# A change to a kernel

A Trainium2 kernel in Tile. Each change is traced through the code before it is run; then its result is given, and at the end why.

## The inputs

From the reference program:

~~~python
D_MODEL = 1024
BATCH = 1
SEQ = 256
DEPTH = 2
N_MIXERS = 2
N_POOL_LAYERS = (DEPTH + 1) // 2
N_MOBA_LAYERS = DEPTH // 2
POOL_WINDOWS = (2, 4, 8, 16)
N_POOL_GROUPS = len(POOL_WINDOWS)
POOL_GROUP = D_MODEL // N_POOL_GROUPS
HEAD_DIM = 64
N_HEADS = D_MODEL // HEAD_DIM
MOBA_BLOCK = 256
MOBA_TOPK = 3
Q_CHUNK = 128
NUM_BUCKETS = 32
MAX_DISTANCE = 1024
D_FF = 4 * D_MODEL
EPS = 1e-6
DEPTH_2 = 1
D_CONV = 1024
CONV_K = 31
D_RNN = 1280
LRU_HEADS = 16
LRU_BLOCK = D_RNN // LRU_HEADS
LRU_CONV_K = 4
LRU_C = 8.0
D_FF_2 = ((int(math.ceil(8 * D_MODEL / 3)) + 255) // 256) * 256
IN_SPLITS = (2 * D_CONV, D_RNN, D_RNN, D_MODEL, D_MODEL)
D_IN = sum(IN_SPLITS)
_drawn_inputs = setup_inputs
def setup_inputs(seed=0):
    out = dict(first_inputs(seed))
    for name, value in second_inputs(seed + 1).items():
        if name != "x":
            out[name + "_2"] = value
    return out
def setup_inputs(seed=0):
    import zlib
    import numpy as np
    out = dict(_drawn_inputs(seed))
    spreads = {}
    factors = {'norm_mix': 7.384,
     'norm_mlp': 3.835,
     'pool_scale': 3.608,
     'norm1_g_2': 4.959,
     'b_in_2': 3.388,
     'conv_dw_b_2': 12.495,
     'conv_ln_g_2': 142.965,
     'conv_ln_b_2': 132.477,
     'conv_b_out_2': 92.867,
     'lru_conv_b_2': 12.586,
     'lru_ba_2': 55.546,
     'lru_bx_2': 46.045,
     'norm2_g_2': 17.816,
     'norm_f_g_2': 23.239}
    for name, (base, spread) in spreads.items():
        noise = np.random.default_rng([zlib.crc32(name.encode()), seed]).standard_normal(out[name].shape)
        drawn = base * np.exp(spread * noise) if base else spread * noise
        out[name] = __import__('jax').numpy.asarray(drawn.astype(out[name].dtype))
    for name, factor in factors.items():
        out[name] = (out[name] * factor).astype(out[name].dtype)
    return out
~~~

## The kernel

This version passes the check below. Parts that the changes do not touch are left out, as marked.

~~~python
from contextlib import ExitStack
import numpy as np
import concourse.bass as bass
import concourse.tile as tile
from concourse import mybir
from concourse._compat import with_exitstack
F32 = mybir.dt.float32
F32R = mybir.dt.float32r
AF = mybir.ActivationFunctionType
ALU = mybir.AluOpType
AX = mybir.AxisListType
P = 128
S = 256
D = 1024
KD = 8
EPS = 1e-6
NH = 16
MASKED = -1e30
BUCKET_STARTS = [*range(16), 16, 21, 27, 35, 46, 59, 77, 99, 128, 166, 216]
RC = 10
DIAG = [(m, k) for b in (0, 5) for m in range(b, b + 5) for k in range(b, b + 5)
        if any(max(128 * m, 80 * h) < min(128 * m + 128, 80 * h + 80)
               and max(128 * k, 80 * h) < min(128 * k + 128, 80 * h + 80) for h in range(16))]
ND = len(DIAG)
SEAMS = [(slice(0, 32), slice(64, P)), (slice(0, 64), slice(96, P)), (slice(0, 32), slice(64, P)), (slice(0, 64), slice(96, P))]
VEC_PARTS = [
    ("b_mod0", 48), ("b_mod1", 48), ("norm_mix0", 8), ("norm_mix1", 8), ("norm_mlp0", 8), ("norm_mlp1", 8),
    ("pool_scale", 8), ("norm_final", 8), ("c", 8), ("norm1", 8), ("b_in", 52), ("conv_b", 8), ("ln_g", 8),
    ("ln_b", 8), ("conv_b_out", 8), ("lru_conv_b", 10), ("lru_conv_w", 40), ("lru_ba", 10), ("lru_bx", 10),
    ("lam", 10), ("norm2", 8), ("norm_f", 8), ("conv_w", 248),
]
VOFF = {}
_o = 0
for _n, _w in VEC_PARTS:
    VOFF[_n] = (_o, _w)
    _o += _w
NV = _o
NCST = 128 + 16 + 1
BG = (11, 15, 2, 10)
HP = 2000
EARLY_AT = (3, 4, 5, 5, 6, 7, 7, 8, 9, 9, 10, 11, 11, 12, 13, 13)
BIAS_AT = 8
OUT = (1, 2, 2, 3)
ND0 = 4
LOADS = "c0 c1 u0 c2 u1 c3 u2 s0 u3 s1 s2 s3"
PROG = "u0.0 u0.1 c2 r e u0.2 u1.0 u1.1 c3 u1.2 e u0.3 u1.3 s0 u2.0 e u2.1 u2.2 u2.3 s1 u3.0 e s2 u3.1 e u3.2 s3 u3.3 e"
SHARE0 = -1
WAIT = (8, 14)
SEQ = ("u4 u5 d0 d1 d2 d3 " + " ".join(f"u{u} d{u - 2}" for u in range(6, 16))).split()
RING = (0,)
NREL, NPOOL, RA, RB, N2, RF = 1, 4, 6, 14, 8, 2
SHARE = (1, 3, 1, 3, 3, 0)
class Stream:
    def __init__(self, tc, pools, raw_bufs, part_bufs, order_after):
        self.tc, self.nc, self.pools, self.order_after = tc, tc.nc, pools, order_after
        self.after, self.last, self.hold = (None, None), None, False
        self.order, self.raw, self.parts, self.at = [], {}, {}, {}
        self.raw_bufs, self.part_bufs = raw_bufs, part_bufs
        self.keep, self.kept, self.urgent = set(), {}, (8, 15)
        self.placed, self.ring = {}, 0
        self.loaded = self.split_next = 0
        self.pool_share = self.pool_next = 0
        self.halves = 0
    def add(self, key, src, kind="split", width=2048, placed=False):
        self.order.append((key, src, kind, width))
        if placed:
            self.placed[key] = None
    def _load(self):
        key, src, kind, width = self.order[self.loaded]
        if key in self.placed:
            t = self.placed[key](f"raw{self.loaded}")
        else:
            t = self.pools["raw"].tile([P, 2048], F32, tag="raw", name=f"raw{self.loaded}")
            self.at[key] = self.ring
            self.ring += 1
        self.nc.sync.dma_start(t[:, :width], src)
        self.raw[key] = t
        self.loaded += 1
    def _split(self):
        i = self.split_next
        self.split_next += 1
        key, src, kind, width = self.order[i]
        if kind != "split":
            return
        with self.tc.high_priority(HP if i in self.urgent else 0):
            self._split_unit(i, key)
    def _split_unit(self, i, key):
        raw = self.raw.pop(key)
        if key in self.keep:
            self.kept[key] = raw
        got = []
        for j in range(2):
            piece = raw[:, j * 1024:(j + 1) * 1024]
            hi = self.pools["hi"].tile([P, 1024], F32R, tag="hi", name=f"hi{i}_{j}")
            lo = self.pools["lo"].tile([P, 1024], F32R, tag="lo", name=f"lo{i}_{j}")
            i_hi = self.nc.scalar.copy(hi, piece)
            if i in self.urgent:
                self.last_urgent = (i_hi, i_hi)
            self.halves += 1
            e = self.nc.gpsimd if self.halves % 3 < self.pool_share or self.pool_next > 0 or (self.pool_share < 0 and j and i not in self.urgent) else self.nc.vector
            self.pool_next -= 1
            i_lo = e.tensor_sub(lo, piece, hi.bitcast(F32))
            for ins, other in zip((i_hi, i_lo), self.after):
                if other is not None and ins.ins.engine == other.ins.engine:
                    self.order_after(ins.ins, other.ins)
            self.last = (i_hi, i_lo)
            got.append((hi, lo))
        self.parts[key] = got
    def release(self, pool_next=0):
        if self.hold:
            self.hold = False
            self.pool_next = pool_next
            self.pump()
    def pump(self):
        more = True
        while more:
            more = False
            if self.loaded < len(self.order) and self._room(self.order[self.loaded][0]):
                self._load()
                more = True
            if not self.hold and self.split_next < self.loaded and (self.order[self.split_next][2] != "split"
                                                  or 2 * len(self.parts) + 2 <= self.part_bufs):
                self._split()
                more = True
    def _room(self, key):
        if key in self.placed:
            return self.placed[key] is not None
        held = [self.at[key] for have in (self.raw, self.kept) for key in have if key in self.at]
        return len(held) < self.raw_bufs
    def whole(self, key):
        return self.kept[key] if key in self.kept else self.raw[key]
    def drop(self, key):
        self.keep.discard(key)
        self.kept.pop(key, None)
        self.pump()
    def take(self, key):
        self.pump()
        if key in self.raw:
            return self.raw[key]
        got = self.parts[key]
        def block(j, n=1):
            hi, lo = got[j // 8]
            c = (j % 8) * P
            return hi[:, c:c + n * P], lo[:, c:c + n * P]
        return block
    def done(self, *keys):
        for key in keys:
            self.raw.pop(key, None)
            self.parts.pop(key, None)
        self.pump()
@with_exitstack
def blocks_kernel(ctx: ExitStack, tc: tile.TileContext, a: dict, out: bass.AP):
    nc = tc.nc
    V, A, T, G = nc.vector, nc.scalar, nc.tensor, nc.gpsimd
    NRAW, NPART = 5, 6
    const = ctx.enter_context(tc.tile_pool(name="const", bufs=1))
    raws = ctx.enter_context(tc.tile_pool(name="raws", bufs=NRAW))
    his = ctx.enter_context(tc.tile_pool(name="his", bufs=NPART))
    los = ctx.enter_context(tc.tile_pool(name="los", bufs=NPART))
    work = ctx.enter_context(tc.tile_pool(name="work", bufs=2))
    psum = ctx.enter_context(tc.tile_pool(name="psum", bufs=8, space=bass.MemoryType.PSUM))
    def bank(name):
        return psum.tile([P, 512], F32, tag="ps", name=name)
    vec = const.tile([P, NV], F32, name="vec")
    nc.sync.dma_start(vec, a["vec"])
    x = const.tile([P, KD, S], F32, name="x")
    nc.sync.dma_start(x, a["xT"])
    cst = const.tile([P, NCST], F32, name="cst")
    nc.sync.dma_start(cst, a["cst"])
    ident, pick = cst[:, :P], cst[:, P + 16:P + 17]
    ones = const.tile([P, P], F32, name="ones")
    V.memset(ones, 1.0)
    def col(name, j=0, n=1):
        o, w = VOFF[name]
        return vec[:, o + j:o + j + n]
    def order_after(ins, other):
        tc.add_manual_dep(ins, other.name, mybir.DependencyInfo(
            mybir.DependencyClass.NoSync, mybir.DependencyReason.DATA), reason="issue order")
    st = Stream(tc, {"raw": raws, "hi": his, "lo": los}, NRAW, NPART, order_after)
    background = []
    groups = [[], []]
    def grouped(ins):
        for other in groups[-2]:
            order_after(ins.ins, other.ins)
        groups[-1].append(ins)
    def next_group():
        groups.append([])
    def run_background(n):
        for _ in range(min(n, len(background))):
            background.pop(0)()
    last_mm, pinned = [None], [None]
    def pin(ins):
        if pinned[0] is not None:
            if pinned[0] is not True:
                order_after(ins.ins, pinned[0].ins)
            pinned[0] = ins
        return ins
    def in_place(ins):
        if last_mm[0] is not None:
            order_after(ins.ins, last_mm[0].ins)
    def mm3(ps, w, act, j, start, stop):
        wh, wl = w
        hi, lo = act
        pin(T.matmul(ps, wh, hi[:, j, :], start=start, stop=False, skip_group_check=True))
        pin(T.matmul(ps, wh, lo[:, j, :], start=False, stop=False, skip_group_check=True))
        last_mm[0] = pin(T.matmul(ps, wl, hi[:, j, :], start=False, stop=stop, skip_group_check=True))
    def unit_mm(key, ps, act, k_major=False, between=None, keep=False):
        block = st.take(key)
        order = [(m, k) for k in range(KD) for m in range(2)] if k_major else [(m, k) for m in range(2) for k in range(KD)]
        for n, (m, k) in enumerate(order):
            if between and n in between:
                between[n]()
            mm3(ps[:, m * S:(m + 1) * S], block(m * 8 + k), act, k, k == 0 and m == 0, k == 7)
        if not keep:
            st.done(key)
    def split_tiles(pool, n, name, tag="", bufs=1):
        hi = pool.tile([P, n, S], F32R, tag="act_hi" + tag, name=name + "_hi", bufs=bufs)
        lo = pool.tile([P, n, S], F32R, tag="act_lo" + tag, name=name + "_lo", bufs=bufs)
        return hi, lo
    class Outer:
        def __init__(self, keys, done, name):
            self.keys, self.done, self.i, self.name = keys, done, 0, name
            self.ps = None
        def start(self):
            if self.ps is None:
                self.ps = [bank(f"{self.name}{q}") for q in range(4)]
        def region(self, m):
            return self.ps[m % 4][:, (m // 4) * S:(m // 4 + 1) * S]
        def step(self, act, base):
            self.start()
            block = st.take(self.keys[self.i])
            for k in range(2):
                for m in range(8):
                    mm3(self.region(m), block(k * 8 + m), act, base + k, self.i == 0 and k == 0 and m < 4, False)
            st.done(self.keys[self.i])
            self.i += 1
        def last_two(self, acts, bases, between=None, hold=False):
# ... lines 238 to 241 left out
            for m in range(8):
                for q in range(2):
                    for k in range(2):
                        mm3(self.region(m), blocks[q](k * 8 + m), acts[q], bases[q] + k, False, q == 1 and k == 1)
                with tc.high_priority(HP), tc.issue_after(ahead[0].ins), tc.issue_after(ahead[1].ins):
                    self.done(m, self.region(m))
                if m == 1 and between:
                    between()
            st.done(*keys)
    class SumSq:
        def __init__(self, name):
            self.name, self.acc, self.count = name, None, 0
        def add(self, src, scale=1.0, behind=None):
            c = self.count
            self.count += 1
            with tc.high_priority(HP):
                sq = work.tile([P, S], F32, tag="sq", name=f"sq_{self.name}{c}", bufs=3)
                A.activation(sq, src, AF.Square, scale=scale)
                if c == 1:
                    self.acc = self.last
                elif c > 1:
                    acc = work.tile([P, S], F32, tag="sa", name=f"sa_{self.name}{c}")
                    ins = V.tensor_add(acc, self.acc, self.last)
                    if behind is not None:
                        order_after(ins.ins, behind.ins)
                    self.acc = acc
                self.last = sq
        def total(self, merged=True):
            with tc.high_priority(HP):
                self.ps = bank("ss_" + self.name)
                parts = [self.acc, self.last]
                if merged:
                    acc = work.tile([P, S], F32, tag="sa", name=f"sa_{self.name}8")
                    V.tensor_add(acc, self.acc, self.last)
                    parts = [acc]
                for s_ in parts:
                    for c in range(2):
                        in_place(pin(T.matmul(self.ps[:, c:c + 1], s_[:, c * P:(c + 1) * P], ones[:, :1],
                                              start=c == 0 and s_ is parts[0], stop=s_ is parts[-1],
                                              skip_group_check=True)))
        def inverse_root(self, eps=EPS):
            with tc.high_priority(HP):
                m = work.tile([P, 2], F32, tag="rs_m", name="rs_m" + self.name)
                V.tensor_scalar(m, self.ps[:, :2], 1.0 / D, eps, op0=ALU.mult, op1=ALU.add)
                w = work.tile([P, 2], F32, tag="rs_w", name="rs_w" + self.name)
                V.reciprocal(w, m)
                r = work.tile([P, 2], F32, tag="rs_r", name="rs_r" + self.name)
                root = A.activation(r, w, AF.Sqrt)
                st.after = (root, st.after[1])
            return r
    def spread(r, name, release=True):
        with tc.high_priority(HP):
            dg = work.tile([P, 2, P], F32, tag="dg", name="dg" + name)
            ps = bank("bc_" + name)
            for q in range(2):
                st.after = (st.after[0], V.tensor_scalar(dg[:, q, :], ident, r[:, q:q + 1], None, op0=ALU.mult))
                in_place(pin(T.matmul(ps[:, q * P:(q + 1) * P], ones, dg[:, q, :], start=q == 0, stop=True,
                                      skip_group_check=True)))
        if release:
            st.release()
        return ps[:, :S]
    SH1, SC1, G1, SH2, SC2, G2 = range(6)
    def add_mod(l, p, units=range(4)):
        for u in units:
            st.add(("mod", l, p, u), a["w_mod_rows"][l * 6 + p - 5, u], "mod")
    def add_quarter(q, *pieces):
        for p in pieces:
            st.add(("mod", 0, p, q), a["w_mod_cols"][p, q], "mod")
    def add_units(name, n, l=None):
        for u in range(n):
            st.add((name, u), a[name][u])
    st.keep = {("w_qk", 0), ("up1", 0), ("up1", 1)} | {("up0", u) for u in range(ND0)}
# ... lines 314 to 318 left out
    for load in LOADS.split():
        n = int(load[1:])
        if load[0] == "u":
            st.add(("up0", n), a["w_up"][0, n], placed=n not in RING)
        else:
            add_quarter(n, SC2 if load[0] == "c" else SH2)
    early = [(l, p, u) for l, p in ((0, G2), (1, SH1), (1, SC1), (1, SC2)) for u in range(4)]
    EARLY = {u: [] for u in range(18)}
# ... lines 327 to 367 left out
    ca = const.tile([P, KD, 32], F32, name="ca")
    csil = const.tile([P, KD], F32, name="csil")
    A.activation(csil, col("c", 0, 8), AF.Silu)
    V.tensor_copy(ca, csil.unsqueeze(2).broadcast_to((P, KD, 32)))
    modc = [const.tile([P, 48], F32, name=f"modc{l}") for l in range(2)]
    mod_ps, mod_acc = {}, {}
    rows = []
    def mod_quarter(p, q):
        w = st.take(("mod", 0, p, q))
        ps = bank(f"modq{p}{q}")
        for k in range(KD):
            g = slice(32 * (k % 4), 32 * (k % 4) + 32)
            pin(T.matmul(ps[g, :S], ca[:, k, :], w[:, k * S:(k + 1) * S], start=k < 4, stop=k >= 4,
                         skip_group_check=True))
        st.done(("mod", 0, p, q))
        with tc.high_priority(HP):
            row = rows[0].tile([P, S], F32, tag="mrow", name=f"modrow{p}{q}", bufs=2)
            A.copy(row, ps[:, :S])
        def end():
            with tc.high_priority(HP):
                pt = bank(f"modt{p}{q}")
                for h in range(2):
                    pin(T.matmul(pt[:, h:h + 1], row[:, h * P:(h + 1) * P], pick, start=h == 0, stop=True,
                                 skip_group_check=True))
                j = p * 8 + 2 * q
                V.tensor_tensor(modc[0][:, j:j + 2], pt[:, :2], col("b_mod0", j, 2), op=ALU.add)
        return end
    def mod_unit_v(pool, l, p, u):
        w = st.take(("mod", l, p, u))
        if u == 0:
            mod_acc[l, p] = pool.tile([P, 1024], F32, tag="kept", name=f"macc{l}{p}", bufs=2 if pool is mp0 else 1)
        acc = mod_acc[l, p]
        for k in range(2):
            c = csil[:, 2 * u + k:2 * u + k + 1]
            if u == 0 and k == 0:
                V.tensor_scalar(acc, w[:, :1024], c, None, op0=ALU.mult)
            else:
                V.scalar_tensor_tensor(acc, w[:, k * 1024:(k + 1) * 1024], c, acc, op0=ALU.mult, op1=ALU.add)
        st.done(("mod", l, p, u))
    def mod_sum_v(l, p):
        ps = mod_ps[l, p] = bank(f"mod{l}{p}")
        for q in range(4):
            T.matmul(ps[32 * q:32 * q + 32, :S], ones[:, :32], mod_acc[l, p][:, q * S:(q + 1) * S], start=True, stop=True,
                     skip_group_check=True)
    def mod_finish(l, p):
        row = work.tile([P, S], F32, tag="ht", name=f"modrow{l}{p}")
        V.tensor_copy(row, mod_ps[l, p][:, :S])
        pt = bank(f"modt{l}{p}")
        for h in range(2):
            T.transpose(pt[:, h * P:(h + 1) * P], row[:, h * P:(h + 1) * P], ident)
        V.tensor_tensor(
            modc[l][:, p * 8:(p + 1) * 8].rearrange("p (q h) -> p q h", h=2),
            pt[:, :S].rearrange("p (h q r) -> p q h r", h=2, q=4)[:, :, :, 0],
            col(f"b_mod{l}", p * 8, 8).rearrange("p (q h) -> p q h", h=2), op=ALU.add)
    def shift_bias(key, l, p, acc, ks=range(KD), first=True, last=True):
        w = st.whole(key).rearrange("p (m k c) -> p m k c", m=2, k=KD)
        for k in ks:
            if first and k == ks[0]:
                V.tensor_scalar(acc, w[:, :, k, :], mod_col(l, p, k), None, op0=ALU.mult)
            else:
                V.scalar_tensor_tensor(acc, w[:, :, k, :], mod_col(l, p, k), acc, op0=ALU.mult, op1=ALU.add)
        if last:
            st.drop(key)
    def shift_sum(acc, name):
        ps = bank("sb_" + name)
        for m in range(2):
            T.matmul(ps[:, m:m + 1], acc[:, m, :], ones[:, :1], start=m == 0, stop=True, skip_group_check=True)
        b = const.tile([P, 2], F32, name="sb_" + name)
        V.tensor_copy(b, ps[:, :2])
        return b
    def scale_split(dst, k, g):
        A.activation(dst[0][:, k, :], x[:, k, :], AF.Copy, scale=g[:, k:k + 1])
        return V.scalar_tensor_tensor(dst[1][:, k, :], x[:, k, :], g[:, k:k + 1], dst[0][:, k, :].bitcast(F32),
                                      op0=ALU.mult, op1=ALU.subtract)
    def lagged(m, ins, dst, g):
        for k in range(m - 1, m + (m == 7)):
            if k >= 0:
                order_after(scale_split(dst, k, g).ins, ins.ins)
    def scale_cols(name, l, p):
        g = const.tile([P, 8], F32, name=f"gs_{name}")
        V.scalar_tensor_tensor(g, modc[l][:, p * 8:(p + 1) * 8], 1.0, col(name, 0, 8), op0=ALU.add, op1=ALU.mult)
        return g
    def mod_col(l, p, j):
        return modc[l][:, p * 8 + j:p * 8 + j + 1]
    def scaled(dst, k, rs, g):
        with tc.high_priority(HP):
            V.scalar_tensor_tensor(dst, x[:, k, :], g[:, k:k + 1], rs, op0=ALU.mult, op1=ALU.mult)
    def shifted(act, k, t, l, p):
        with tc.high_priority(HP):
            A.activation(act[0][:, k, :], t, AF.Identity, bias=mod_col(l, p, k))
            V.scalar_tensor_tensor(act[1][:, k, :], t, mod_col(l, p, k), act[0][:, k, :].bitcast(F32), op0=ALU.add,
                                   op1=ALU.subtract)
    fb = ctx.enter_context(tc.tile_pool(name="fb", bufs=1))
    dram = ctx.enter_context(tc.tile_pool(name="scratch", bufs=1, space=bass.MemoryType.DRAM))
    pl = ExitStack()
    pp = pl.enter_context(tc.tile_pool(name="pp", bufs=1))
    rows.append(pp)
    ss = SumSq("a0")
    for k in range(KD):
        ss.add(x[:, k, :])
    ends = [mod_quarter(SH1, 0)]
    ss.total(False)
    ends.append(mod_quarter(SC1, 0))
    ends.pop(0)()
    rs0 = pp.tile([P, S], F32, name="rs0")
    V.tensor_copy(rs0, spread(ss.inverse_root(), "a0"))
    pooled = [pp.tile([P, KD, S], F32, name=f"pool_{n}") for n in ("x", "m")]
    def window_means(gi, wn):
        hp = pp.tile([P, 2, 16 + S], F32, tag="hp", name=f"hp{gi}", bufs=2)
        V.memset(hp[:, :, :16], 0.0)
        kk = slice(2 * gi, 2 * gi + 2)
        V.tensor_tensor(hp[:, :, 16:], x[:, kk, :], rs0.unsqueeze(1).broadcast_to((P, 2, S)), op=ALU.mult)
        A.copy(pooled[0][:, kk, :], hp[:, :, 16:])
        cur, lo_c, step = hp, 0, 1
        while step < wn:
            nx = pp.tile([P, 2, 16 + S], F32, tag="win", name=f"win{gi}_{step}", bufs=2)
            lo_c += step
            V.tensor_tensor(nx[:, :, lo_c:], cur[:, :, lo_c:], cur[:, :, lo_c - step:16 + S - step], op=ALU.add)
            cur, step = nx, 2 * step
        V.tensor_scalar(pooled[1][:, kk, :], cur[:, :, 16:], 1.0 / wn, None, op0=ALU.mult)
        for k in range(2):
            V.tensor_mul(pooled[1][:, 2 * gi + k, :wn], cur[:, k, 16:16 + wn], cst[:, P:P + wn])
    st.pool_share = SHARE0
    for gi, wn in enumerate((2, 4, 8, 16)):
        window_means(gi, wn)
    gq = const.tile([P, 3, 8], F32, name="gq")
    def quarter_factor(i, q, name, p):
        j = p * 8 + 2 * q
        V.scalar_tensor_tensor(gq[:, i, 2 * q:2 * q + 2], modc[0][:, j:j + 2], 1.0, col(name, 2 * q, 2), op0=ALU.add,
                               op1=ALU.mult)
    pool_hl = split_tiles(pp, 8, "pooled")
    def pool_inputs(q):
        quarter_factor(0, q, "norm_mix0", SC1)
        kk = slice(2 * q, 2 * q + 2)
        for k in (2 * q, 2 * q + 1):
            for t in pooled:
                i = A.activation(t[:, k, :], t[:, k, :], AF.Identity, scale=gq[:, 0, k:k + 1], bias=mod_col(0, SH1, k))
                if q == 3:
                    order_after(i.ins, st.last[0].ins)
        i = V.tensor_sub(pooled[1][:, kk, :], pooled[1][:, kk, :], pooled[0][:, kk, :])
        if q == 3:
            order_after(i.ins, st.last[1].ins)
        A.copy(pool_hl[0][:, kk, :], pooled[1][:, kk, :])
        V.tensor_sub(pool_hl[1][:, kk, :], pooled[1][:, kk, :], pool_hl[0][:, kk, :].bitcast(F32))
    for q in range(1, 4):
        for p in (SH1, SC1):
            ends.append(mod_quarter(p, q))
            ends.pop(0)()
            if p == SH1:
                pool_inputs(q - 1)
    ends.pop(0)()
    pool_inputs(3)
    ss = SumSq("b0")
    block = st.take(("w_pool", 0))
    ends.append(mod_quarter(G1, 0))
    for q in range(4):
        ps = bank(f"pool{q}")
        for m in range(2):
            for k in range(2):
                mm3(ps[:, m * S:(m + 1) * S], block(q * 4 + m * 2 + k), pool_hl, 2 * q + k, m == 0 and k == 0, k == 1)
        if q == 3:
            st.done(("w_pool", 0))
        ends.append(mod_quarter(G1, q + 1) if q < 3 else mod_quarter(SC2, 0))
        ends.pop(0)()
        j = G1 * 8 + 2 * q
        V.tensor_mul(gq[:, 1, 2 * q:2 * q + 2], modc[0][:, j:j + 2], col("pool_scale", 2 * q, 2))
        for m in range(2):
            k = 2 * q + m
            V.scalar_tensor_tensor(x[:, k, :], ps[:, m * S:(m + 1) * S], gq[:, 1, k:k + 1], x[:, k, :],
                                   op0=ALU.mult, op1=ALU.add)
            ss.add(x[:, k, :])
    pinned[0] = True
    ends.append(mod_quarter(SC2, 1))
    ends.pop(0)()
    ss.total(False)
    ends.pop(0)()
    for q in range(2):
        quarter_factor(2, q, "norm_mlp0", SC2)
    pl.close()
    bp = ExitStack()
    bpool = bp.enter_context(tc.tile_pool(name="bp", bufs=1))
    mps = ExitStack()
    mp0 = mps.enter_context(tc.tile_pool(name="mp0", bufs=2))
    spots = [n for n in range(ND0) if n not in RING]
    for i, n in enumerate(spots):
        where = (mp0, "kept") if i < 2 else (bpool, "bias")
        st.placed["up0", n] = lambda name, w=where: w[0].tile([P, 2048], F32, tag=w[1], name=name, bufs=2)
    st.pump()
    rows[0] = mp0
    part = split_tiles(fb, 8, "hs_mlp0", "A")
    act = split_tiles(fb, 8, "h_mlp0", "B")
    first_ps = {}
    sums = [(mp0 if u < ND0 - 2 else fb).tile([P, 2, P], F32, tag=("sums", "sacc")[u >= ND0 - 2], name=f"sums{u}",
                                              bufs=(ND0 - 2, 2)[u >= ND0 - 2]) for u in range(ND0)]
    known, through = [], set()
    def scale_known(q):
        if q > 1:
            quarter_factor(2, q, "norm_mlp0", SC2)
        for k in (2 * q, 2 * q + 1):
            with tc.high_priority(HP):
                scale_split(part, k, gq[:, 2, :])
    def shift_units():
        for u in sorted(first_ps):
            for q in known:
                if u < ND0 and (u, q) not in through:
                    shift_bias(("up0", u), 0, SH2, sums[u], (2 * q, 2 * q + 1), q == known[0], len(known) == 4 and q == known[-1])
                    through.add((u, q))
    def shift_known(q):
        known.append(q)
        shift_units()
        for k in (2 * q, 2 * q + 1):
            t = work.tile([P, S], F32, tag="ht", name=f"ht_mlp0{k}")
            scaled(t, k, root, gq[:, 2, :])
            shifted(act, k, t, 0, SH2)
    after_end = []
    for q in range(2):
        scale_known(q)
    root = const.tile([P, S], F32, name="root")
    def flush():
        while ends:
            ends.pop(0)()
            after_end.pop(0)()
    for token in PROG.split():
        if token == "e":
            flush()
            continue
        if token == "r":
            V.tensor_copy(root, spread(ss.inverse_root(), "b0"))
            continue
        kind, n, *q = token[0], *map(int, token[1:].split("."))
        if kind in "cs":
            ends.append(mod_quarter((SH2, SC2)[kind == "c"], n))
            after_end.append(lambda n=n, f=(shift_known, scale_known)[kind == "c"]: f(n))
            continue
        if n not in first_ps:
            first_ps[n] = bank(f"up0_{n}")
        block = st.take(("up0", n))
        for k in (2 * q[0], 2 * q[0] + 1):
            for m in range(2):
                mm3(first_ps[n][:, m * S:(m + 1) * S], block(m * 8 + k), part, k, k == 0 and m == 0, k == 7)
        if q[0] == 3:
            st.done(("up0", n))
        shift_units()
    def position_rows(mp):
        relx = mp.tile([33, NH], F32, tag="t512", name="relx")
        G.memset(relx, MASKED)
        G.dma_start(relx[:32, :], a["rel"])
        oneh = mp.tile([33, 384], F32, tag="t512", name="oneh")
        G.dma_start(oneh, a["oneh"])
        bps = bank("bias_rows")
        T.matmul(bps[:NH, :384], relx, oneh, start=True, stop=True)
        brow = mp.tile([NH, 384], F32, tag="q512", name="brow")
        V.tensor_copy(brow, bps[:NH, :384])
        d1 = dram.tile([NH, 384], F32, name="d1")
        G.dma_start(d1, brow)
        for h in range(2):
            t = bpool.tile([P, 8, 256], F32, tag="bias", name=f"bias{h}", bufs=2)
            G.dma_start(t, bass.AP(tensor=d1.tensor, offset=d1.offset + h * 8 * 384, ap=[[1, P], [384, 8], [1, 256]]))
            bias.append(t)
    bias = []
    def backwards(ap):
        return ap.rearrange("p (c s) -> p c s", c=2)[:, :, ::-1]
    def hidden_evac(mp, ps, name, root=None, b=None):
        t = mp.tile([P, 512], F32, tag="t512", name="relu" + name)
        if b is None:
            A.activation(t, ps, AF.Relu)
        else:
            for m in range(2):
                c = slice(m * S, (m + 1) * S)
                V.tensor_tensor(t[:, c], ps[:, c], root, op=ALU.mult)
                A.activation(t[:, c], t[:, c], AF.Relu, bias=b[:, m:m + 1])
        q = mp.tile([P, 512], F32, tag="q512", name="relusq" + name)
        V.tensor_mul(q, t, t)
        hi, lo = split_tiles(mp, 2, "hid" + name, bufs=3)
        A.activation(hi.rearrange("p a b -> p (a b)"), t, AF.Square)
        V.tensor_sub(lo.rearrange("p a b -> p (a b)"), q, hi.rearrange("p a b -> p (a b)").bitcast(F32))
        return hi, lo
    def mlp(l, mp, act, after, extras, hold, first=None):
        def done(m, ps):
            after(m, V.scalar_tensor_tensor(x[:, m, :], ps, mod_col(l, G2, m), x[:, m, :], op0=ALU.mult, op1=ALU.add))
        hid = {}
        down = Outer([(f"down{l}", u) for u in range(16)], done, f"down{l}")
        def waiting(n):
            for u in sorted(first_ps):
                if u <= n:
                    if u == 0:
                        flush()
                        shift_units()
                    hid[u] = hidden_evac(mp, first_ps.pop(u), f"0_{u}", root, shift_sum(sums[u], f"up0_{u}"))
        for token in SEQ if l == 0 else [t for u in range(16) for t in (f"u{u}", f"d{u - 2}")[:1 + (u >= 2)]]:
            u = int(token[1:])
            if token[0] == "d":
# ... lines 660 to 662 left out
                continue
            ps = bank(f"up{l}_{u}")
            if first and u < first[0]:
                unit_mm((f"up{l}", u), ps, first[1], u == 0, None if u else first[2])
# ... lines 667 to 681 left out
    sq0 = fb.tile([P, 2, P], F32, tag="sacc", name="sacc", bufs=2)
# ... lines 683 to 696 left out
    def after0(m, i):
        if m == 0:
            xg0.extend(split_tiles(fb, 8, "xg_mix1", "A"))
        ss.add(x[:, m, :], 1.0, i)
        lagged(m, i, xg0, gmix[0])
    mlp(0, mp0, act, after0, extras0, True)
    mps.close()
    at = ExitStack()
    ap = at.enter_context(tc.tile_pool(name="ap", bufs=1))
    ssa = ss
    act = split_tiles(fb, 8, "h_mix1", "B")
    def mix1_root():
        V.tensor_copy(root, spread(ssa.inverse_root(), "a1", False))
        for k in range(KD):
            if k == NREL:
                st.release(NPOOL)
            t = work.tile([P, S], F32, tag="ht", name=f"ht_mix1{k}")
            scaled(t, k, root, gmix[0])
            shifted(act, k, t, 1, SH1)
    qks = {}
    st.pool_share = 2
    ps = bank("qkp0")
    unit_mm(("w_qk", 0), ps, xg0, True, {RA: ssa.total, RB: mix1_root})
    b = shift_sum(sq0, "qk0")
    qk = qks[0] = ap.tile([P, 2, S], F32, tag="qk", name="qk0", bufs=2)
    z = ap.tile([P, S], F32, name="q0")
# ... lines 723 to 727 left out
    vt = ap.tile([P, 2, D], F32, name="vt")
    vps = [bank(f"v{q}") for q in range(4)]
    for u in range(4):
        block = st.take(("w_v", u))
# ... lines 732 to 749 left out
    def add_attn(m, ps):
        if m == 0:
            xg1.extend(split_tiles(fb, 8, "xg_mlp1", "B"))
        i = V.scalar_tensor_tensor(x[:, m, :], ps, mod_col(1, G1, m), x[:, m, :], op0=ALU.mult, op1=ALU.add)
        ss.add(x[:, m, :], 1.0, i)
        lagged(m, i, xg1, g)
# ... lines 756 to 758 left out
    def scores(u):
        qk = qks.pop(u)
        sp = [bank(f"s{u}_{h}") for h in range(2)]
        for q, cq in enumerate(cuts):
            for h in range(2):
                r = slice(64 * h, 64 * h + 64)
                T.matmul(sp[h][:, cq], qk[r, 0, q * P:(q + 1) * P], qk[r, 1, :P + q * P], start=q == 0, stop=True,
                         skip_group_check=True)
        for h in range(2):
            hd = 2 * u + h
            e = es[hd] = ap.tile([P, 384], F32, tag="e", name=f"e{hd}", bufs=4)
            mx = ap.tile([P, 8], F32, tag="mx", name=f"mx{hd}", bufs=4)
            for q, cq in enumerate(cuts):
                V.tensor_tensor(e[:, cq], sp[h][:, cq], bias[hd // 8][:, hd % 8, (1 - q) * P:], op=ALU.add)
                V.tensor_reduce(mx[:, q:q + 1], e[:, cq], axis=AX.X, op=ALU.max, negate=True)
            for q, cq in enumerate(cuts):
                last_exp[0] = A.activation(e[:, cq], e[:, cq], AF.Exp, bias=mx[:, q:q + 1],
# ... lines 776 to 779 left out
    def turn(u):
        for h in range(2):
            hd = 2 * u + h
            e = es.pop(hd)
            pt = bank(f"pt{hd}")
            for c in range(3):
                T.transpose(pt[:, c * P:(c + 1) * P], e[:, c * P:(c + 1) * P], ident)
            pTs[hd] = ap.tile([P, 384], F32, tag="pT", name=f"pT{hd}", bufs=3)
            A.copy(pTs[hd], pt[:, :384])
    def weigh(u):
        po = bank(f"po{u}")
        pT = [pTs.pop(2 * u + h) for h in range(2)]
        for c in range(2):
            for h in range(2):
                hd = 2 * u + h
                r = slice(64 * h, 64 * h + 64)
                T.matmul(po[r, c * P:S], vt[:, c, hd * 64:(hd + 1) * 64], pT[h][:, c * S:S + c * P], start=c == 0,
                         stop=c == 1, skip_group_check=True)
        o_hi, o_lo = (backwards(o[:, u, :]) for o in o_hl)
        po = po[:, :S].rearrange("p (c s) -> p c s", c=2)
        A.copy(o_hi, po)
        V.tensor_sub(o_lo, po, o_hi.bitcast(F32))
    for u in range(8):
        if u >= 1:
            ps = bank(f"qkp{u}")
            unit_mm(("w_qk", u), ps, act, False, {13: lambda: turn(u - 2)} if u >= 2 else None)
            qk = qks[u] = ap.tile([P, 2, S], F32, tag="qk", name=f"qk{u}", bufs=2)
            A.activation(backwards(qk[:, 0, :]), ps[:, :S].rearrange("p (c s) -> p c s", c=2), AF.Copy, scale=0.125)
            A.copy(qk[:, 1, :], ps[:, S:])
        if u >= 1:
# ... lines 810 to 818 left out
    sl = const.tile([P, 6, RC], F32, name="sl")
    lam = col("lam", 0, RC)
    order_after(V.tensor_scalar(sl[:, 0, :], lam, -1.0, None, op0=ALU.mult).ins, last_exp[1].ins)
    V.tensor_tensor(sl[:, 1, :], lam, sl[:, 0, :], op=ALU.min)
    order_after(A.activation(sl[:, 1, :], sl[:, 1, :], AF.Exp).ins, last_exp[0].ins)
    V.tensor_scalar(sl[:, 2, :], sl[:, 1, :], 2.0, None, op0=ALU.add)
    V.reciprocal(sl[:, 2, :], sl[:, 2, :])
# ... lines 826 to 844 left out
    sh = [fb.tile([P, 2, P], F32, tag="sacc", name=f"sacc{u}", bufs=2) for u in range(2)]
    for u in range(2):
        shift_bias(("up1", u), 1, SH2, sh[u])
    weigh(7)
    wo.last_two((o_hl, o_hl), (4, 6), None, True)
    at.close()
    bp.close()
    ssb = ss
    st.pool_share = 0
    act = split_tiles(fb, 8, "h_mlp1", "A")
    def mlp1_root():
        V.tensor_copy(root, spread(ssb.inverse_root(), "b1", False))
        for k in range(KD):
            if k == NREL:
                st.release(NPOOL)
            t = work.tile([P, S], F32, tag="ht", name=f"ht_mlp1{k}")
            scaled(t, k, root, g)
            shifted(act, k, t, 1, SH2)
    gn = const.tile([P, 8], F32, name="gn")
    V.tensor_mul(gn, col("norm_final", 0, 8), col("norm1", 0, 8))
    def extras1(mp, u):
        if 3 <= u < 7:
            mod_unit_v(mp, 1, G2, u - 3)
        if u == 7:
            mod_sum_v(1, G2)
        if u == 8:
            mod_finish(1, G2)
        if u == 1:
            root_weights()
    ss = SumSq("f1")
    wn = const.tile([P, 8], F32, name="wn")
    def root_weights():
        wt = work.tile([P, 8], F32, tag="wt", name="wt")
        wr = work.tile([P, 8], F32, tag="wt", name="wr")
        order_after(V.tensor_mul(wt, col("norm_final", 0, 8), col("norm_final", 0, 8)).ins, st.after[1].ins)
        V.tensor_scalar(wt, wt, EPS, None, op0=ALU.add)
        order_after(A.activation(wn, wt, AF.Sqrt).ins, st.after[0].ins)
        V.reciprocal(wr, wn)
        V.tensor_mul(wr, wr, wt)
        V.tensor_add(wn, wn, wr)
        V.tensor_scalar(wn, wn, 0.5, None, op0=ALU.mult)
    xg = []
    def after1(m, i):
        if m == 0:
            xg.extend(split_tiles(fb, 8, "xg", "B"))
        ss.add(x[:, m, :], wn[:, m:m + 1], i)
        lagged(m, i, xg, gn)
    with tc.tile_pool(name="mp1", bufs=2) as mp1:
        mlp(1, mp1, act, after1, extras1, False, (2, xg1, {RA: ssb.total, RB: mlp1_root}, sh, lambda: root))
    st.pool_share = SHARE[0]
    sbs = ExitStack()
    sb = sbs.enter_context(tc.tile_pool(name="sb", bufs=1))
    act_in = split_tiles(fb, 8, "h_in", "A")
    r1 = sb.tile([P, S], F32, name="r1")
    rr = sb.tile([P, S], F32, name="rr")
    rx_ps = []
    def in_root():
        V.tensor_copy(rr, spread(ss.inverse_root(EPS * EPS), "in"))
        for k in range(KD):
            t = work.tile([P, S], F32, tag="ht", name=f"ht_in{k}")
            scaled(t, k, rr, gn)
            A.copy(act_in[0][:, k, :], t)
            V.tensor_sub(act_in[1][:, k, :], t, act_in[0][:, k, :].bitcast(F32))
    for u in range(2):
        rx_ps.append(bank(f"rx{u}"))
        unit_mm(("w_rx", u), rx_ps[u], xg, u == 0, ({6: ss.total}, {RF: in_root})[u])
    def in_unit(key, name, k_major=False):
        ps = bank(name)
        unit_mm(key, ps, act_in, k_major)
        return ps.rearrange("p (m s) -> p m s", m=2)
    up = sb.tile([P, KD, 30 + S], F32, tag="tD", name="up")
    V.memset(up[:, :, :30], 0.0)
    cv = sb.tile([P, KD, S], F32, name="cv")
    xr = sb.tile([P, RC, 3 + S], F32, tag="tA", name="xr")
    V.memset(xr[:, :, :3], 0.0)
    xb = fb.tile([P, RC, S], F32, tag="act_hiB", name="xb", bufs=1)
    conv_ps = {}
    def conv_begin(j):
        conv_ps[j] = bank(f"conv{j}")
        A.activation(conv_ps[j][:, :S], up[:, j, :S], AF.Identity, scale=col("conv_w", j * 31), bias=col("conv_b", j))
    def conv_tap(j, k):
        ps = conv_ps[j][:, :S]
        V.scalar_tensor_tensor(cv[:, j, :] if k == 30 else ps, up[:, j, k:k + S], col("conv_w", j * 31 + k), ps,
                               op0=ALU.mult, op1=ALU.add)
    def residual(k):
        V.scalar_tensor_tensor(x[:, k, :], x[:, k, :], col("norm_final", k), r1, op0=ALU.mult, op1=ALU.mult)
    for u in range(5):
        if u < 2:
            z = sb.tile([P, 2, S], F32, tag=("tB", "tC")[u], name=f"rxz{u}")
# ... lines 934 to 937 left out
        for m in range(2):
            j = 2 * u + m
            A.activation(xr[:, j, 3:], z[:, m, :], AF.Identity, bias=col("b_in", 16 + j))
            A.activation(xb[:, j, :], xr[:, j, :S], AF.Identity, scale=col("lru_conv_w", j * 4), bias=col("lru_conv_b", j))
            for k in range(1, 4):
                V.scalar_tensor_tensor(xb[:, j, :], xr[:, j, k:k + S], col("lru_conv_w", j * 4 + k), xb[:, j, :],
                                       op0=ALU.mult, op1=ALU.add)
    ra = sb.tile([P, RC, S], F32, tag="tB", name="ra")
    ii = sb.tile([P, RC, S], F32, tag="tC", name="ii")
    def gates(which, half):
        dst, bias_name = ((ra, "lru_ba"), (ii, "lru_bx"))[which]
        w = st.take(("w_gate", 2 * which + half))
        ps = {}
        base = 5 * half
        def block(m, k, rows, cols, start, stop):
            c = (DIAG.index((m, k)) - half * (ND // 2)) * P
            T.matmul(ps[m][cols, :S], w[rows, c + cols.start:c + cols.stop], xb[rows, k, :], start=start, stop=stop,
                     skip_group_check=True)
        every = slice(0, P)
        for m in range(base, base + 5):
            ps[m] = bank(f"gate{which}_{m}")
            block(m, m, every, every, True, m == base + 4)
            if m > base:
                low, high = SEAMS[m - base - 1]
                block(m - 1, m, low, high, False, m - 1 == base)
                block(m, m - 1, high, low, False, False)
                grouped(A.activation(dst[:, m - 1, :], ps[m - 1][:, :S], AF.Sigmoid, bias=col(bias_name, m - 1)))
        m = base + 4
        grouped(A.activation(dst[:, m, :], ps[m][:, :S], AF.Sigmoid, bias=col(bias_name, m)))
        st.done(("w_gate", 2 * which + half))
    st.pool_share = SHARE[1]
    for u in range(8):
        z = in_unit(("w_glu", u), f"glu{u}")
        sg = work.tile([P, S], F32, tag="ht", name=f"sg{u}")
# ... lines 972 to 979 left out
    th = sb.tile([P, RC, S], F32, tag="tA", name="th")
    def pr(m):
        return slice(2 * m, 2 * m + 2)
    def lru_a(m):
        for j in (2 * m, 2 * m + 1):
            grouped(A.activation(th[:, j, :], ra[:, j, :], AF.Tanh, scale=sl[:, 4, j:j + 1]))
        V.tensor_mul(ii[:, pr(m), :], ii[:, pr(m), :], xb[:, pr(m), :])
    def lru_b(m):
        for j in (2 * m, 2 * m + 1):
            grouped(A.activation(ra[:, j, :], ra[:, j, :], AF.Exp, scale=sl[:, 5, j:j + 1]))
        A.activation(xb[:, pr(m), :], ra[:, pr(m), :], AF.Square)
        V.scalar_tensor_tensor(th[:, pr(m), :], xb[:, pr(m), :], 1.0, th[:, pr(m), :], op0=ALU.add, op1=ALU.mult)
    def lru_c(m):
        grouped(A.activation(th[:, pr(m), :], th[:, pr(m), :], AF.Sqrt))
        V.tensor_mul(ii[:, pr(m), :], ii[:, pr(m), :], th[:, pr(m), :])
        for j in (2 * m, 2 * m + 1):
            V.tensor_tensor_scan(xb[:, j, :], ra[:, j, :], ii[:, j, :], 0.0, op0=ALU.mult, op1=ALU.add)
    def lru_d(m):
        for j in (2 * m, 2 * m + 1):
            grouped(A.activation(rgl[:, j, :], rgl[:, j, :], AF.Gelu_apprx_tanh))
# ... lines 1000 to 1003 left out
    rgl = fb.tile([P, RC, S], F32, tag="act_loB", name="rgl", bufs=1)
    st.pool_share = SHARE[2]
# ... lines 1006 to 1009 left out
        for _ in range(5):
# ... lines 1011 to 1014 left out
    gg = [sb.tile([P, KD, S], F32, tag=t, name=f"gg{t}") for t in ("tA", "tG")]
    p_hl = [sb.tile([P, RC, S], F32R, tag=t, name=f"p_{n}") for n, t in (("hi", "tB"), ("lo", "tC"))]
    def prod(m):
        V.tensor_mul(xb[:, pr(m), :], xb[:, pr(m), :], rgl[:, pr(m), :])
        A.copy(p_hl[0][:, pr(m), :], xb[:, pr(m), :])
        V.tensor_sub(p_hl[1][:, pr(m), :], xb[:, pr(m), :], p_hl[0][:, pr(m), :].bitcast(F32))
    st.pool_share = SHARE[3]
# ... lines 1022 to 1028 left out
    st.pool_share = SHARE[4]
# ... lines 1030 to 1034 left out
    lru_out.step(p_hl, 2)
    lnps = bank("lnsum")
    for j in range(KD):
        T.matmul(lnps[:, :S], ones, cv[:, j, :], start=j == 0, stop=j == 7)
    mean = sb.tile([P, S], F32, name="mean")
    A.activation(mean, lnps[:, :S], AF.Copy, scale=1.0 / D)
    ss = SumSq("ln")
    for j in range(KD):
# ... lines 1043 to 1050 left out
    for j in range(KD):
        V.tensor_mul(cv[:, j, :], cv[:, j, :], rs)
        t = work.tile([P, S], F32, tag="ht", name=f"ut{j}")
        A.activation(t, cv[:, j, :], AF.Silu, scale=col("ln_g", j), bias=col("ln_b", j))
        A.copy(u_hl[0][:, j, :], t)
        V.tensor_sub(u_hl[1][:, j, :], t, u_hl[0][:, j, :].bitcast(F32))
    m_hl = [sb.tile([P, KD, S], F32R, tag=t, name=f"m_{n}") for n, t in (("hi", "tB"), ("lo", "tC"))]
    def mix_in(m, ps):
        t = work.tile([P, S], F32, tag="ht", name=f"mt{m}")
        V.scalar_tensor_tensor(t, ps, col("conv_b_out", m), gg[0][:, m, :], op0=ALU.add, op1=ALU.mult)
        V.tensor_add(t, t, gg[1][:, m, :])
        A.copy(m_hl[0][:, m, :], t)
        V.tensor_sub(m_hl[1][:, m, :], t, m_hl[0][:, m, :].bitcast(F32))
    st.pool_share = SHARE[5]
# ... lines 1065 to 1078 left out
    def add_mix(m, ps):
        i = V.tensor_add(x[:, m, :], x[:, m, :], ps)
        A.activation(act[0][:, m, :], x[:, m, :], AF.Copy, scale=col("norm2", m))
        V.scalar_tensor_tensor(act[1][:, m, :], x[:, m, :], col("norm2", m), act[0][:, m, :].bitcast(F32), op0=ALU.mult,
                               op1=ALU.subtract)
        ss.add(x[:, m, :], 1.0, i)
# ... lines 1085 to 1090 left out
    fp = ctx.enter_context(tc.tile_pool(name="fp", bufs=2))
    r2 = fp.tile([P, S], F32, name="r2", bufs=1)
    ss = SumSq("fin")
    xo = fp.tile([P, KD, S], F32, name="xo", bufs=1)
    def add_ffn(m, ps):
        i = V.tensor_add(x[:, m, :], x[:, m, :], ps)
        ss.add(x[:, m, :], 1.0, i)
        A.activation(xo[:, m, :], x[:, m, :], AF.Copy, scale=col("norm_f", m))
    def get_r2():
        V.tensor_copy(r2, spread(sn.inverse_root(), "n2"))
# ... lines 1101 to 1103 left out
    def ffn_evac(u, ps):
# ... lines 1105 to 1107 left out
        z = fp.tile([P, 2, S], F32, tag="fz", name=f"fz{u}")
        V.tensor_tensor(z, ps.rearrange("p (m s) -> p m s", m=2), r2.unsqueeze(1).broadcast_to((P, 2, S)), op=ALU.mult)
        s_ = fp.tile([P, S], F32, tag="fs", name=f"fs{u}")
        i = A.activation(s_, z[:, 0, :], AF.Silu)
        if u == 21:
            order_after(A.activation(wn[:, :1], wn[:, :1], AF.Sqrt).ins, i.ins)
        t = fp.tile([P, S], F32, tag="ft", name=f"ft{u}")
        V.tensor_mul(t, s_, z[:, 1, :])
        A.copy(cur[0][:, u % 2, :], t)
        V.tensor_sub(cur[1][:, u % 2, :], t, cur[0][:, u % 2, :].bitcast(F32))
    for u in range(23):
        if u < 22:
            ps = bank(f"ff{u}")
            unit_mm(("w_13", u), ps, act, u == 0, ({14: sn.total}, {N2: get_r2})[u] if u < 2 else None)
            pend.append((u, ps))
# ... lines 1123 to 1135 left out
def lay_out(inp):
    f = lambda n: np.asarray(inp[n], dtype=np.float32)
    def cols(v):
        return v.reshape(-1, P).T
    def mo(w):
        m = w.shape[1] // 256
        return w.reshape(8, P, m, 2, P).transpose(2, 1, 3, 0, 4).reshape(m, P, 2048)
    def pair(w, v):
        m = w.shape[1] // P
        return np.stack([w.reshape(8, P, m, P), v.reshape(8, P, m, P)]).transpose(3, 2, 0, 1, 4).reshape(m, P, 2048)
    def ko(w):
        return w.reshape(-1, 2, P, 1024).transpose(0, 2, 1, 3).reshape(-1, P, 2048)
# ... lines 1148 to 1166 left out
    for j in range(384):
        dist = 255 - j
        b = 32 if dist < 0 else max(i for i, s0 in enumerate(BUCKET_STARTS) if s0 <= dist)
        oneh[b, j] = 1.0
    gate = np.zeros((4, P, 13, P), np.float32)
# ... lines 1172 to 1199 left out
def kernel(**inputs):
# ... lines 1201 to 1205 left out
    for name, v in lay_out(inputs).items():
        v = np.ascontiguousarray(v)
        arrays[f"in_{name}_dram"] = v
        args[name] = nc.dram_tensor(f"in_{name}_dram", v.shape, mybir.dt.from_np(v.dtype), kind="ExternalInput").ap()
    out = nc.dram_tensor("out_0_dram", (P, KD, S), F32, kind="ExternalOutput").ap()
# ... lines 1211 to 1216 left out
~~~

## The check

Each version is built for the chip and then run in the instruction-level simulator with its race detector on. The run must end, and the outputs must be finite and agree with the reference within bounds. A version can fail by a data race, a semaphore race, a deadlock, NaN or inf, wrong values, a read of memory that it has not written, or a refusal by the build. The simulator fills memory that was never written with NaN and refuses most reads of bytes that still belong to an earlier tile. Tile gives a tile its slot at its first write; tiles of one tag take their slots in the order in which the code first writes them, while other ready work may be reordered; a deadlock over slots is found when the kernel is built. The race detector takes semaphore waits and drains, with what follows from them, as order. Queue order serves between TensorE's matmuls and transposes, except in the row-tile case below; on another engine it does not order a compute instruction's write after an earlier compute instruction's read, whatever the distance. It also counts as data races, when nothing orders them, two engines on one PSUM bank and 32-partition quadrant, reads included; two matmuls from different row tiles of one tiling mode into one bank and quadrant; and two Pool instructions in which different Q7 cores both read or both write the same 16 partitions, the cores being counted from each operand's start partition. A wait on an engine's compute instruction covers its earlier compute instructions. Most reads of SBUF or PSUM bytes last written under another tensor's name are refused, padding included.

## Change 1, to the kernel above

~~~diff
--- before.py
+++ after.py
@@ -43,7 +43,8 @@
 OUT = (1, 2, 2, 3)
 ND0 = 4
 LOADS = "c0 c1 u0 c2 u1 c3 u2 s0 u3 s1 s2 s3"
-PROG = "u0.0 u0.1 c2 r e u0.2 u1.0 u1.1 c3 u1.2 e u0.3 u1.3 s0 u2.0 e u2.1 u2.2 u2.3 s1 u3.0 e s2 u3.1 e u3.2 s3 u3.3 e"
+PROG = "c2 u0.0 e u0.1 u0.2 u1.0 c3 u1.1 e u1.2 u0.3 s0 u1.3 e r u2.0 u2.1 s1 u2.2 e s2 u2.3 e s3 u3.0 e u3.1 u3.2 u3.3"
+WARM = 0
 SHARE0 = -1
 WAIT = (8, 14)
 SEQ = ("u4 u5 d0 d1 d2 d3 " + " ".join(f"u{u} d{u - 2}" for u in range(6, 16))).split()
@@ -435,8 +436,10 @@
         b = const.tile([P, 2], F32, name="sb_" + name)
         V.tensor_copy(b, ps[:, :2])
         return b
-    def scale_split(dst, k, g):
-        A.activation(dst[0][:, k, :], x[:, k, :], AF.Copy, scale=g[:, k:k + 1])
+    def scale_split(dst, k, g, behind=None):
+        i = A.activation(dst[0][:, k, :], x[:, k, :], AF.Copy, scale=g[:, k:k + 1])
+        if behind is not None:
+            order_after(i.ins, behind.ins)
         return V.scalar_tensor_tensor(dst[1][:, k, :], x[:, k, :], g[:, k:k + 1], dst[0][:, k, :].bitcast(F32),
                                       op0=ALU.mult, op1=ALU.subtract)
     def lagged(m, ins, dst, g):
@@ -565,7 +568,7 @@
             quarter_factor(2, q, "norm_mlp0", SC2)
         for k in (2 * q, 2 * q + 1):
             with tc.high_priority(HP):
-                scale_split(part, k, gq[:, 2, :])
+                scale_split(part, k, gq[:, 2, :], st.last_urgent[0])
     def shift_units():
         for u in sorted(first_ps):
             for q in known:
@@ -587,6 +590,10 @@
         while ends:
             ends.pop(0)()
             after_end.pop(0)()
+    if WARM:
+        warm = bank("warm")
+        for _ in range(WARM):
+            pin(T.matmul(warm[:, :S], ident, x[:, 0, :], start=True, stop=True, skip_group_check=True))
     for token in PROG.split():
         if token == "e":
             flush()
~~~

### Trace

**Step 1. The hunks in order.**
- Hunk 1: `PROG` gets a new token order, and `WARM = 0` is added. `PROG` drives the matmuls into banks `up0_0`..`up0_3`, the `mod_quarter` calls, the flushes, and the write of `root` (token `r`).
- Hunk 2: `scale_split` gains `behind=None`, and its ScalarE activation may get an issue-order edge.
- Hunk 3: `scale_known` passes `st.last_urgent[0]` as `behind`.
- Hunk 4: a warm-up loop of matmuls into a bank `warm`, guarded by `if WARM:`.

**Step 2. The guard.** With `WARM = 0`, `if WARM:` is false. No bank is requested and no matmul is emitted, so hunk 4 adds no instruction.

**Step 3. The new edge on ScalarE.** Does `st.last_urgent` exist when `scale_known(0)` first reads it? `__init__` does not set it. It is set in `_split_unit` by `if i in self.urgent: self.last_urgent = (i_hi, i_hi)`, with urgent indices 8 and 15. The `st.add` lines before `LOADS` are left out. The printed uses suggest eight SH1/SC1 quarters, then `w_pool` as index 8, four G1 quarters as 9..12, c0 13, c1 14 and u0 15. On that count `w_pool` was split before `st.take(("w_pool", 0))`, and u0 is split by the `st.pump()` calls that follow.

Could the edge close a cycle? `i_hi` is `nc.scalar.copy(hi, piece)`, on the same engine as the activation, and it was traced earlier. It needs the raw load and one of six `hi` slots, of which `w_pool` and u0 use four. It does not need `part`. The edge points backward in trace order, so no cycle arises here.

The other caller, `lagged`, calls `scale_split(dst, k, g)`, so `behind` is None there.

**Step 4. State before the loop.** Do `ends` and `after_end` pair up? After the pooling loop, `ends` holds SC2 quarter 0. SC2 quarter 1 is appended, and two pops empty the list. `after_end = []` is new, so both start empty. `scale_known(0)` and `scale_known(1)` have run, so `part` columns k = 0..3 are written. `root = const.tile([P, S], F32, name="root")` is only a `tile()` call; it writes nothing.

**Step 5. First trips of the new `PROG`.**
- `c2`: `mod_quarter(SC2, 2)` is appended, with `scale_known(2)` queued.
- `u0.0`: k = 0, 1, both written.
- `e`: `end()` writes `modc[0]` for quarter 2, then `scale_known(2)` writes `part` k = 4, 5.
- `u0.1`, `u0.2`: k = 2..5, written.
- `u1.0`: k = 0, 1, written.
- `c3`, `u1.1`, `e`: `scale_known(3)` writes k = 6, 7.
- `u1.2`, `u0.3`: k = 4, 5 and 6, 7, written. `st.done(("up0", 0))` follows.

The `part` reads are all covered. `shift_units()` after each `u` token loops over an empty `known`, so it emits nothing.

**Step 6. Middle trip: `s0 u1.3 e r`.** For `s0`, kind is "s", so `(SH2, SC2)[kind == "c"]` gives SH2, and `f=(shift_known, scale_known)[kind == "c"]` gives `shift_known`. `u1.3` multiplies k = 6, 7 and releases u1. Then `e` calls `flush()`, which runs `end()` and then `shift_known(0)`.

In `shift_known(0)`, `known` becomes `[0]`. `shift_units()` runs `shift_bias` for u = 0 and 1 with `ks = (0, 1)`. It reads `st.whole(("up0", u))`, both in `st.kept`, and `modc[0]` SH2 columns 0, 1, which `end()` just wrote. That part is sound.

Next, for k = 0: `scaled(t, k, root, gq[:, 2, :])`, which emits `V.scalar_tensor_tensor(dst, x[:, k, :], g[:, k:k + 1], rs, ...)` with `rs = root`. Who has written `root` by now?

**Step 7. Writers of `root`.** Before this point the only candidate is `V.tensor_copy(root, spread(ss.inverse_root(), "b0"))` in the branch `if token == "r"`. In the new string `r` stands directly after the `e` that flushes `s0`. The other printed writers, in `mix1_root` and `mlp1_root`, come much later. Between `const.tile(...)` and this flush no printed line touches `root`, and all lines between are printed.

In the old string, `r` preceded the first `e`, and `s0` came later, so every read had its writer. The move of `r` past the first `shift_known` removes that.

Could scheduling put the copy first? Dependencies follow the order in which accesses are traced. The read is traced before the write, so the later copy can only be ordered after the read as write-after-read. No data edge makes the read wait for the copy. `scaled` also runs under `tc.high_priority(HP)`.

So for k = 0 and 1 the VectorE instruction reads 128 × 1 KiB of `root` that nobody has written under that name.

**Step 8. Form of the failure.** Tile gives a tile its slot at its first write, so at this read `root` has no written contents. If the build lays out an address for it, the simulator finds bytes never written, or bytes last written under another tensor's name. Were NaN to be read, it would pass through `t` into `act[0][:, 0:2, :]`, but the unwritten read comes first. The Trainium skill does not say how the builder treats a read with no writer, so a refusal at build remains possible.

**Step 9. The remaining trips.** After `r`: `u2.0 u2.1 s1 u2.2 e s2 u2.3 e s3 u3.0 e u3.1 u3.2 u3.3`.
- Each `s` is flushed by the next `e`, and the list is empty at the end, so the missing final `e` loses nothing.
- u2's parts fit with u0 and u1 (2·2 + 2 = 6). u3 is split once u0 is done, before `u3.0`.
- At the last `e`, `known` is `[0, 1, 2, 3]` and u = 3 is in `first_ps`, so all four `sums` get their last step and the four kept `up0` units are dropped.
- Ring: u0, c2, c3, s0 and s1 fill five slots, and s2 enters when c2 is done; u1, u2 and u3 are placed elsewhere.
- PSUM: `ss_b0` stays live until `r`. With `up0_0`, `up0_1`, one `modq` and one `modt` it makes five of eight banks. `bc_b0` and the later `up0_2`, `up0_3` also fit.

No second fault shows here. The bodies of `mlp` and `last_two` are partly left out, but the finding does not depend on them.

**Step 10. Weighing.** The first `shift_known` reads `root` before any instruction writes it, because `r` was moved behind the flush of `s0`. It follows from the trace order on every schedule. The hunk 2 and 3 edge and the warm-up loop are harmless by comparison. The forecast is failure by a read of memory never written, with a build refusal the next most likely form.

Verdict before the run: it reads memory that it has not written, or goes out of bounds (chance of passing: 3 in 100).

### Result

The version read memory that it had not written, or went out of bounds.

~~~text
RuntimeError: Attempt to read data for sbuf tensor root_637 (id: 127) accessed memory that's uninitialized
~~~

## Trying a fix

Steps 6 and 7 found this: the sbuf tensor root_637 (id 127) is `root`, read uninitialized by the first `shift_known`. The new `PROG` sets it off. A repair must trace the `r` copy before the flush of `s0`; no other printed read precedes its writer.

~~~diff
--- before.py
+++ after.py
@@ -44,5 +44,5 @@
 ND0 = 4
 LOADS = "c0 c1 u0 c2 u1 c3 u2 s0 u3 s1 s2 s3"
-PROG = "c2 u0.0 e u0.1 u0.2 u1.0 c3 u1.1 e u1.2 u0.3 s0 u1.3 e r u2.0 u2.1 s1 u2.2 e s2 u2.3 e s3 u3.0 e u3.1 u3.2 u3.3"
+PROG = "c2 u0.0 e u0.1 u0.2 u1.0 c3 u1.1 e u1.2 u0.3 s0 u1.3 r e u2.0 u2.1 s1 u2.2 e s2 u2.3 e s3 u3.0 e u3.1 u3.2 u3.3"
 WARM = 0
 SHARE0 = -1
~~~

With `r` before that `e`, the copy into `root` is traced before `shift_known(0)`, so each read waits for it. The rest of the new order stays. Banks `ss_b0`, `up0_0`, `up0_1`, one `modq`, `bc_b0` and one `modt` make six of eight. The pinned matmuls of `spread` need only earlier results, so no cycle appears. What remains is a second fault in left-out lines that the early stop hid. Chance of passing: 88 in 100.

The patched version passed the check.

The run confirms that tracing the `r` copy before the flush of `s0` cures the fault, and no second fault showed; the patched version was not run on a chip. The rest of the new token order, the ScalarE edge and the idle `WARM` loop stay. Given up is the flush of `s0` ahead of the `spread` matmuls: `pin` now puts them before the transposing matmuls of that flush.

## Why change 1 failed

The deciding rule is that dependencies are tracked from accesses in the order of the code, so a read traced ahead of the tile's first writer has no write to wait for. The check's message bears it out: it reports an unwritten read where the code's order puts the read first. Before the change, `r` stood ahead of every `s` token, which protected these lines.

A chip would be harmed (not run): by the code, `act` columns 0 and 1 would be built from whatever bytes lay in that SBUF space instead of the inverse root.

The trace in hindsight. The forecast of failure was right. Step 7 decided it, with step 6 supplying the order of the flush.

Step 8 left open a refusal at build; the result settles that the program was built and the read refused in simulation. Step 3's unit indices rested on left-out `st.add` lines and were marked as a count from uses. That its edge on `st.last_urgent[0]` is harmless is borne out by the patched version, which keeps it and passes. Step 9 named no second fault, and the run showed none.

To carry over. When a change reorders code emission, list the tiles that each emitted call reads, taking a deferred call at the flush that runs it, and check that a write of the bytes read is traced earlier, whether by a token, by an earlier flush or before the loop.
